# A change to a kernel

A Trainium2 kernel in raw Bass. Each change is traced through the code before it is run; then its result is given, and at the end why.

## The inputs

From the reference program:

~~~python
D_MODEL = 1024
BATCH = 1
SEQ = 128
DEPTH = 1
DEC_BATCH = 1
DEC_SEQ = 512
PAST_LEN = 256
GRID_W = 64
MIX_WIDTH = D_MODEL
ATTN_WIDTH = MIX_WIDTH // 2
N_HEADS = 8
HEAD_DIM = ATTN_WIDTH // N_HEADS
SGU_WIDTH = MIX_WIDTH - ATTN_WIDTH
SGU_GROUPS = 4
SGU_GROUP_DIM = SGU_WIDTH // SGU_GROUPS
CHUNK = 128
WIN_H_MAX = 8
WIN_W = 16
Q_BLOCK = 128
IN_WIDTH = 3 * ATTN_WIDTH + 2 * SGU_WIDTH
N_EXPERTS = 16
N_EXPERT_GROUPS = 4
EXPERTS_PER_GROUP = N_EXPERTS // N_EXPERT_GROUPS
TOP_K = 2
D_EXPERT = 256
EPS = 1e-6
NEG = -1e30
kernel_name = "hybrid_natten_sgu_moe_diffusion_step"
_drawn_inputs = setup_inputs
def setup_inputs(seed: int = 0) -> dict:
    key = jax.random.key(seed)
    ks = jax.random.split(key, 26)
    f32 = jnp.float32
    def nrm(k, shape, scale):
        return jax.random.normal(k, shape, f32) * scale
    D = D_MODEL
    kv_shape = (DEC_BATCH, DEPTH, PAST_LEN, N_HEADS, HEAD_DIM)
    return {
        "x_prompt": nrm(ks[0], (BATCH, SEQ, D), 1.0),
        "x_sample": nrm(ks[1], (DEC_BATCH, DEC_SEQ, D), 1.0),
        "cache_k": nrm(ks[2], kv_shape, 1.0),
        "cache_v": nrm(ks[3], kv_shape, 1.0),
        "c": nrm(ks[4], (DEC_BATCH, D), 1.0),
        "c_ctx": nrm(ks[5], (D,), 1.0),
        "w_ada": nrm(ks[6], (DEPTH, D, 6 * D), 0.5 * D ** -0.5),
        "b_ada": nrm(ks[7], (DEPTH, 6 * D), 0.02),
        "norm1_w": 1.0 + nrm(ks[8], (DEPTH, D), 0.02),
        "norm2_w": 1.0 + nrm(ks[9], (DEPTH, D), 0.02),
        "w_in": nrm(ks[10], (DEPTH, D, IN_WIDTH), D ** -0.5),
        "q_norm_w": 1.0 + nrm(ks[11], (DEPTH, HEAD_DIM), 0.02),
        "k_norm_w": 1.0 + nrm(ks[12], (DEPTH, HEAD_DIM), 0.02),
        "rpb": nrm(ks[13], (DEPTH, N_HEADS, 2 * WIN_H_MAX - 1, 2 * WIN_W - 1), 0.1),
        "w_sgu": nrm(ks[14], (DEPTH, SGU_GROUPS, CHUNK, CHUNK), CHUNK ** -0.5),
        "b_sgu": 1.0 + nrm(ks[15], (DEPTH, SGU_GROUPS, CHUNK), 0.1),
        "sgu_ln_w": 1.0 + nrm(ks[16], (DEPTH, SGU_GROUPS, SGU_GROUP_DIM), 0.02),
        "sgu_ln_b": nrm(ks[17], (DEPTH, SGU_GROUPS, SGU_GROUP_DIM), 0.02),
        "w_out": nrm(ks[18], (DEPTH, MIX_WIDTH, D), MIX_WIDTH ** -0.5),
        "w_router": nrm(ks[19], (D, N_EXPERTS), D ** -0.5),
        "b_router": nrm(ks[20], (N_EXPERTS,), 0.01),
        "w1": nrm(ks[21], (DEPTH, N_EXPERTS, D, D_EXPERT), D ** -0.5),
        "w3": nrm(ks[22], (DEPTH, N_EXPERTS, D, D_EXPERT), D ** -0.5),
        "w2": nrm(ks[23], (DEPTH, N_EXPERTS, D_EXPERT, D), D_EXPERT ** -0.5),
    }
def setup_inputs(seed=0):
    import zlib
    import numpy as np
    out = dict(_drawn_inputs(seed))
    spreads = {}
    factors = {'cache_k': 2.786,
     'norm1_w': 3.099,
     'q_norm_w': 29.331,
     'k_norm_w': 9.838,
     'rpb': 26.789,
     'sgu_ln_w': 22.547,
     'sgu_ln_b': 23.019,
     'norm2_w': 8.0,
     'b_sgu': 4.397,
     'b_router': 5.76}
    for name, (base, spread) in spreads.items():
        noise = np.random.default_rng([zlib.crc32(name.encode()), seed]).standard_normal(out[name].shape)
        drawn = base * np.exp(spread * noise) if base else spread * noise
        out[name] = __import__('jax').numpy.asarray(drawn.astype(out[name].dtype))
    for name, factor in factors.items():
        out[name] = (out[name] * factor).astype(out[name].dtype)
    return out
~~~

## The kernel

This version passes the check below. Parts that the changes do not touch are left out, as marked.

~~~python
from contextlib import ExitStack
import concourse.bass as bass
from concourse import mybir
F32 = mybir.dt.float32
F32R = mybir.dt.float32r
BF16 = mybir.dt.bfloat16
F16 = mybir.dt.float16
U32 = mybir.dt.uint32
I32 = mybir.dt.int32
ALU = mybir.AluOpType
ACT = mybir.ActivationFunctionType
X = mybir.AxisListType.X
P = 128
D = 1024
KD = D // P
GRID_W, GRID_H = 64, 8
HEADS, HD = 8, 64
AW = HEADS * HD
GROUPS = 4
TILES = 5
TOK = TILES * P
CTX, LAT = 0, 1
COLS = P // GRID_H
CACHE = 256
WIN_W, HALF_W = 16, 8
RPB_W = 2 * WIN_W - 1
RPB_H = 2 * GRID_H - 1
RPB_PAD = 16
RUN = (GRID_H - 1) * RPB_W + 3 * COLS
EXPERTS, EG, EPG = 16, 4, 4
DE = 256
MAX_BLOCKS = EXPERTS + 10
SHARED = EXPERTS // 2 - 1
POOL_TILES = 3
NEG = -1e30
EPS = 1e-6
CHUNK = KD * 512
RING = 4
COND = 32
LAT_DVE = 5
INNER, LEFT_EDGE, RIGHT_EDGE = 0, 3, 5
def build(nc, t_in, t_out):
    (x_prompt, x_sample, cache_kt, cache_v, c, c_ctx, w_ada, b_ada, norm1_w, norm2_w, w_in, q_norm_w,
     k_norm_w, rpb_runs, w_sgu_t, b_sgu, ln_w, ln_b, w_out, w_router, b_router, w1, w3, w2) = t_in
    y_prompt, y_sample, new_k, new_v = t_out
    ctx = ExitStack()
    with ctx:
        def sb(name, shape, dt=F32):
            return ctx.enter_context(nc.sbuf_tensor(name, shape, dt))
        def sb_both(name, n):
            with nc.sbuf_tensor(name, [P, n], F32) as plain:
                pass
            return plain, sb(name + "_r", [P, n], F32R)
        def sem(name):
            return ctx.enter_context(nc.semaphore(name))
        ada_rows = nc.dram_tensor("ada_rows", (6, 2, D), F32, kind="Internal").ap()
        h2_rows = nc.dram_tensor("h2_rows", (TOK, D), F32, kind="Internal").ap()
        slot_out = nc.dram_tensor("slot_out", (MAX_BLOCKS * P, D), F32, kind="Internal").ap()
# ... lines 59 to 69 left out
        hu, hu_r = sb_both("hu", KD * TOK + GROUPS * TOK)
# ... lines 71 to 81 left out
        x_sb = qk[:, :].rearrange("p (t n) -> p t n", t=TILES)
# ... lines 83 to 96 left out
        junk = xt[:, 0:D]
# ... lines 98 to 108 left out
        ada_s = sb("ada_s", [P, D])
        masks = {m: ada_s[:, i * P:(i + 1) * P] for i, m in enumerate(("left", "right", "from", "upto", "both"))}
        x1_part = [xt[:, D + s * 512:D + (s + 1) * 512] for s in range(2)]
        def sg_hi(j, t):
            if j < 3:
                return rs_r[:, j * TOK + t * P:j * TOK + (t + 1) * P]
            return rs_r[:, 3 * TOK:3 * TOK + P] if t == 0 else hu_r[:, 56 * P + (t - 1) * P:56 * P + t * P]
# ... lines 116 to 123 left out
        before = sb("before", [P, P], BF16)
# ... lines 125 to 127 left out
        at = [0]
        def cut(n, shape=None, dt=F32):
            a = small[:, at[0]:at[0] + n]
            at[0] += n
            a = a if dt == F32 else a.bitcast(dt)
            return a if shape is None else a.rearrange(shape[0], **shape[1])
        cond = cut(16, ("p (c k) -> p c k", dict(c=2)))
        fold = cut(2)
# ... lines 136 to 139 left out
        xss, xms, xr = cut(5), cut(5), cut(5)
# ... lines 141 to 156 left out
        def rcut(n):
            a = norms[:, r_at[0]:r_at[0] + n]
            r_at[0] += n
            return a
        banks = [ctx.enter_context(nc.psum_tensor(f"bank{i}", [P, 512], F32)) for i in range(8)]
        cond_in, small_in, norms_in, cache_in, slab_in = [sem(n) for n in (
            "cond_in", "small_in", "norms_in", "cache_in", "slab_in")]
        x_in = [sem(f"x_in{t}") for t in range(TILES)]
        ring_in = [sem(f"ring_in{s}") for s in range(RING)]
        zero_ready, slots_zeroed, bias_ready = sem("zero_ready"), sem("slots_zeroed"), sem("bias_ready")
        fold_ready, ada1_done, bias_zeroed, rows_ready = [sem(n) for n in (
            "fold_ready", "ada1_done", "bias_zeroed", "rows_ready")]
        ones_ready, n2_in, consts_ready, rstd_ready, norm_rstd_ready, n_rstd2 = [sem(n) for n in (
            "ones_ready", "n2_in", "consts_ready", "rstd_ready", "norm_rstd_ready", "n_rstd2")]
        silu_ready, ada_done, ada_copied, col_done, cols_ready = [sem(n) for n in (
            "silu_ready", "ada_done", "ada_copied", "col_done", "cols_ready")]
        ss_ready, ms_ready, xn_ready, xT_done, xT_act, xT_dve = [sem(n) for n in (
            "ss_ready", "ms_ready", "xn_ready", "xT_done", "xT_act", "xT_dve")]
        hi_free, hT_hi_ready, hT_val, hT_pool, hT_lo_ready, win_hi, win_lo, wout_hi, wout_lo = [sem(n) for n in (
            "hi_free", "hT_hi_ready", "hT_val", "hT_pool", "hT_lo_ready", "win_hi", "win_lo", "wout_hi", "wout_lo")]
# ... lines 177 to 198 left out
        back_in = [sem(f"back_in{t}") for t in range(TILES)]
        fin_first, fin_moe, fin_ready, fin_last, fin_out = [sem(n) for n in (
            "fin_first", "fin_moe", "fin_ready", "fin_last", "fin_out")]
        dve_step, pool_step, act_step = [sem(n) for n in ("dve_step", "pool_step", "act_step")]
        chunks = [(("in", 0), 0, 3), (("ada", 0), 1, None), (("ada", 1), 2, None), (("ada", 2), 1, None),
                  (("ada", 3), 2, None), (("in", 1), 1, 2), (("in", 2), 0, 3), (("in", 4), 1, 2), (("in", 3), 0, 3),
                  (("ada", 4), 1, None), (("ada", 5), 2, None), (("ada", 6), 0, None), (("ada", 7), 3, None),
                  (("ada", 8), 1, None), (("ada", 9), 2, None), (("ada", 10), 0, None), (("ada", 11), 3, None),
                  (("out", 0), 0, 3), (("out", 1), 1, 2)]
        slot_of = {key: slot for key, slot, _ in chunks}
        hi_slot = {key: hi for key, _, hi in chunks}
        nth_of = {key: sum(s == slot for _, s, _ in chunks[:n + 1]) for n, (key, slot, _) in enumerate(chunks)}
        def user_before(key, slot):
            for other, s, hi in reversed(chunks[:[c[0] for c in chunks].index(key)]):
                if slot in (s, hi):
                    return other
            return None
        ada_v = w_ada.rearrange("(p k) n -> p k n", k=KD)
        in_v = w_in.rearrange("(p k) n -> p k n", k=KD)
        out_v = w_out.rearrange("(k p) n -> p k n", k=KD)
        def tile_rows(prompt, sample, t):
            return prompt if t == 0 else sample[(t - 1) * P:t * P]
        proj = [(0, "q", t) for t in range(TILES)] + [(1, "k", t) for t in range(TILES)] \
# ... lines 222 to 231 left out
        def positions(ap, t):
            if t == 0:
                return ap[..., 0:P]
            return ap[..., P + t - 1:TOK:4]
# ... lines 236 to 239 left out
        def span(t):
            i = t - 1
            lo, hi = max(i - 1, 0), min(i + 1, 3)
            return lo, hi - lo + 1, (LEFT_EDGE if i == 0 else RIGHT_EDGE if i == 3 else INNER)
        def key_tiles(t):
            return 1 if t == 0 else span(t)[1] + 2
        def used(key):
            kind, j = key
            if kind == "ada":
                return (ada1_done, j + 1) if j < 4 else (ada_done, j // 4)
            if kind == "in":
                return proj_done, max(n for n, p in enumerate(proj) if p[0] == j) + 1
            return wout_done, TILES * (j + 1)
        TE = TILES * EXPERTS
# ... lines 254 to 274 left out
        block = ctx.enter_context(nc.Block())
        @block.sync
        def _(sp):
            def store_rows(g):
                sp.wait_ge(rows_ready, g + 1)
                for q in range(4):
                    v, half = 2 + 2 * g + q // 2, q % 2
                    sp.dma_start(ada_rows[v, :, half * 512:(half + 1) * 512],
                                 ada_s[32 * q:32 * q + 2, g * 512:(g + 1) * 512]).then_inc(row_out, 16)
            for t in range(TILES):
                sp.dma_start(x_sb[:, t, :], tile_rows(x_prompt, x_sample, t)).then_inc(x_in[t], 16)
            for key, slot, _ in chunks:
                kind, j = key
                if (kind, j) == ("ada", 4):
                    sp.wait_ge(zero_ready, 1)
                    fill = slot_out[EXPERTS * P:].rearrange("(p b) (v n) -> p (b v) n", p=P, n=256)
                    sp.dma_start(fill, zero[:].unsqueeze(1).to_broadcast((P, fill.shape[1], 256))).then_inc(
                        slots_zeroed, 16)
                last = user_before(key, slot)
                if last:
                    sp.wait_ge(*used(last))
                if (kind, j) == ("out", 0):
                    store_rows(0)
                    store_rows(1)
                src = {"ada": ada_v, "in": in_v, "out": out_v}[kind]
                sp.dma_start(ring[slot], src[:, :, 512 * j:512 * (j + 1)]).then_inc(ring_in[slot], 16)
            sp.wait_ge(wout_done, TILES)
            sp.wait_ge(bc_in, 96)
            for p in range(2):
                for v, src in enumerate((w1, w3)):
                    sp.dma_start(w13[p][:, v, :], src[p].rearrange("(p k) f -> p (k f)", k=KD)).then_inc(w13_in[p], 16)
            for t in range(TILES):
                sp.wait_ge(h2_ready, t + 1)
                sp.dma_start(h2_rows[t * P:(t + 1) * P], h2[t % 2]).then_inc(h2_out[t % 2], 16)
            sp.wait_ge(wout_done, 2 * TILES)
            for p in range(2):
                sp.dma_start(w2s[p], w2[p].rearrange("(p k) n -> p k n", k=2)).then_inc(w2_in[p], 16)
            sp.wait_ge(table_ready, 1)
            more = sp.value_load(ebi[0:1, 27:28], min_val=SHARED, max_val=MAX_BLOCKS // 2 - 1)
            def load(p, b):
                e = sp.value_load(ebi[0:1, bass.ds(b, 1)], min_val=0, max_val=EXPERTS - 1)
                for v, src in enumerate((w1, w3)):
                    sp.dma_start(w13[p][:, v, :], src[bass.ds(e, 1)].rearrange(
                        "e (p k) f -> p (e k f)", k=KD)).then_inc(w13_in[p], 16)
                return e
            def load2(p, e):
                sp.dma_start(w2s[p], w2[bass.ds(e, 1)].rearrange("e (p k) n -> p (e k) n", k=2)).then_inc(w2_in[p], 16)
            with sp.Fori(0, more) as i:
                for p in range(2):
                    sp.wait_ge(w13_done, 2 * i + p + 1)
                    e = load(p, 2 * i + p + 2)
                    sp.wait_ge(y_done, 2 * i + p + 1)
                    load2(p, e)
            for t in range(TILES):
                if t < POOL_TILES:
                    sp.wait_ge(fin_ready, t + 1)
                else:
                    sp.wait_ge(fin_last, t - POOL_TILES + 1)
                sp.dma_start(tile_rows(y_prompt, y_sample, t), y_fin[t]).then_inc(fin_out, 16)
            sp.wait_ge(fin_out, 16 * TILES)
        @block.gpsimd
        def _(pool):
            steps_done = [0]
            def link(ins):
                steps_done[0] += 1
                ins.then_inc(pool_step, 1)
                pool.wait_ge(pool_step, steps_done[0])
# ... lines 342 to 348 left out
            nc.gpsimd.affine_select(out=ident[:], in_=ones[:], pattern=[[-1, P]], compare_op=ALU.is_equal,
                                    fill=0.0, base=0, channel_multiplier=1).then_inc(consts_ready, 1)
            nc.gpsimd.affine_select(out=before[:], in_=ones_b[:], pattern=[[1, P]], compare_op=ALU.is_gt,
                                    fill=0.0, base=0, channel_multiplier=-1).then_inc(consts_ready, 1)
            pool.wait_ge(consts_ready, 3)
            for t in range(TILES):
                pool.wait_ge(ms_ready, t + 1)
                nc.gpsimd.tensor_tensor(xr[:, t:t + 1], xms[:, t:t + 1], mhalf[:, 0:1], ALU.pow).then_inc(rstd_ready, 1)
            pool.wait_ge(zero_ready, 1)
            pool.dma_start(qw, q_norm_w.partition_broadcast(P)).then_inc(norms_in, 16)
            pool.dma_start(kw, k_norm_w.partition_broadcast(P)).then_inc(norms_in, 16)
            pool.dma_start(lnw, ln_w.partition_broadcast(P)).then_inc(norms_in, 16)
            pool.dma_start(lnb, ln_b.partition_broadcast(P)).then_inc(norms_in, 16)
            pool.dma_start(bsg, b_sgu.partition_broadcast(P)).then_inc(norms_in, 16)
            pool.dma_start(wsT, w_sgu_t).then_inc(norms_in, 16)
            pool.dma_start(ckT, cache_kt).then_inc(cache_in, 16)
            pool.dma_start(cv, cache_v.rearrange("(t p) d -> p t d", p=P)).then_inc(cache_in, 16)
            pool.dma_start(wr_sb[:], w_router.rearrange("(p k) n -> p k n", k=KD)).then_inc(cache_in, 16)
            pool.dma_start(brt, b_router.partition_broadcast(P)).then_inc(cache_in, 16)
            pool.wait_ge(cols_ready, 2)
            pool.wait_ge(xT_act, TILES)
            pool.wait_ge(xT_dve, TILES)
            for k in range(LAT_DVE, KD):
                pool.wait_ge(hT_hi_ready, KD + k + 1)
                nc.gpsimd.tensor_scalar(hT[:, k, P:], hT[:, k, P:], colA[:, k, LAT:LAT + 1], colB[:, k, LAT:LAT + 1],
                                        ALU.mult, ALU.add).then_inc(hT_pool, 1)
            def mask(name, rel, side, src):
                first = GRID_H * COLS * rel
                link(nc.gpsimd.affine_select(
                    out=masks[name], in_=src, pattern=[[side * GRID_H, COLS], [0, GRID_H]],
                    compare_op=ALU.is_ge, fill=NEG,
                    base=(first + GRID_H * HALF_W + GRID_H - 1) if side > 0 else GRID_H * (HALF_W - 1) - first,
                    channel_multiplier=-side))
            pool.wait_ge(col_done, 2)
            mask("left", -1, 1, zero[:, 0:P])
            mask("right", 1, -1, zero[:, 0:P])
            mask("from", 0, 1, zero[:, 0:P])
            mask("upto", 0, -1, zero[:, 0:P])
            mask("both", 0, -1, masks["from"])
            for i, n in enumerate(rows):
                w = 4 if proj[n][1] == "gv" else HEADS
                pool.wait_ge(normed_ms, i + 1)
                nc.gpsimd.tensor_tensor(rsq[i % 2][:, 0:w], msq[i % 2][:, 0:w], mhalf[:, 0:w],
# ... lines 392 to 416 left out
            pool.wait_ge(row_out, 16 * 8)
            pool.wait_ge(scored, len(steps))
            pool.wait_ge(pv_done, len(steps))
            for cnd in range(2):
                pool.dma_start(g1b[:, cnd, :], ada_rows[2, cnd].partition_broadcast(P)).then_inc(g1_in, 16)
            for t in range(TILES):
                pool.dma_start(x_sb[:, t, :], tile_rows(x_prompt, x_sample, t)).then_inc(x_again, 16)
            pool.wait_ge(win_ready, len(steps) - HEADS)
            for cnd in range(2):
                for v in range(3):
                    pool.dma_start(bc[:, v, cnd, :], ada_rows[3 + v, cnd].partition_broadcast(P)).then_inc(bc_in, 16)
            for out, step, base, per_row in ((desc, -1, EXPERTS, 0), (iota_b, 1, 0, 0), (iota_p, 1, 0, 0),
                                             (first_slot, P, 0, 0), (next_blk, -P, P * (EXPERTS - 1), 0),
                                             (tokid, P, 0, 1)):
                nc.gpsimd.iota(out, pattern=[[step, out.shape[1]]], base=base, channel_multiplier=per_row,
                               allow_small_or_imprecise_dtypes=True).then_inc(bm_ready, 1)
            for t in range(TILES):
                pool.wait_ge(ms2_ready, t + 1)
                nc.gpsimd.tensor_tensor(xr[:, t:t + 1], xms[:, t:t + 1], mhalf[:, 0:1], ALU.pow).then_inc(n_rstd2, 1)
            pool.wait_ge(hot_b_ready, 1)
            nc.gpsimd.tensor_tensor(hot_bt.rearrange("p (t b) -> p t b", t=TILES),
# ... lines 438 to 443 left out
            def hold(i):
                nc.gpsimd.tensor_tensor(held[:, i:i + 1], mhalf[:, 0:1], mhalf[:, 0:1], ALU.mult)
            def gather(b, p):
                nc.gpsimd.tensor_copy(idx1[p], gidx[:, bass.ds(b, 1)]).then_inc(idx_ready, 1)
                pool.wait_ge(idx_ready, b + 1)
                hold(p)
                nc.gpsimd.indirect_dma_start(out=hg[p], out_offset=None, in_=h2_rows,
                                             in_offset=bass.IndirectOffsetOnAxis(ap=idx1[p], axis=0)
                                             ).then_inc(hg_in[p], 16)
# ... lines 453 to 466 left out
            for t in range(POOL_TILES):
                pool.wait_ge(fin_moe, t + 1)
                nc.gpsimd.tensor_tensor(y_fin[t], y_fin[t], x_sb[:, t, :], ALU.add).then_inc(fin_ready, 1)
        @block.scalar
        def _(act):
# ... lines 472 to 474 left out
                act.dma_start(bcol, b_ada[0:2 * D].rearrange("(v p k) -> p v k", p=P, k=KD)).then_inc(small_in, 16)
                act.dma_start(n1w, norm1_w.rearrange("(p k) -> p k", k=KD)).then_inc(small_in, 16)
            act.wait_ge(cond_in, 32)
            act.wait_ge(consts_ready, 3)
            nc.scalar.activation(silT[:, :, 0:2].rearrange("p k c -> p c k"), cond, ACT.Silu).then_inc(silu_ready, 1)
            def copy_xT(t):
                act.wait_ge(xT_done, t + 1)
                nc.scalar.activation(hT[:, 0:4, t * P:(t + 1) * P], banks[2 * (t % 3)][:].rearrange(
                    "p (k n) -> p k n", n=P), ACT.Copy).then_inc(xT_act, 1)
            for t in range(TILES):
                act.wait_ge(x_in[t], 16)
                if t:
                    act.wait_ge(ss_ready, t)
                nc.scalar.activation(junk, x_sb[:, t, :], ACT.Square, accum_out=xss[:, t:t + 1]).then_inc(ss_ready, 1)
            for t in range(TILES):
                copy_xT(t)
            def split_hi(key, piece, ready):
                if piece == 0:
                    act.wait_ge(ring_in[slot_of[key]], 16 * nth_of[key])
                    last = user_before(key, hi_slot[key])
                    if last:
                        act.wait_ge(*used(last))
                ks = slice(2 * piece, 2 * piece + 2)
                nc.scalar.activation(ring_r[hi_slot[key]][:, ks, :], ring[slot_of[key]][:, ks, :],
                                     ACT.Copy).then_inc(ready, 1)
            for piece in range(4):
                split_hi(("in", 0), piece, win_hi)
            act.wait_ge(cols_ready, 2)
            act.wait_ge(xT_dve, TILES)
            for cnd, ts in ((CTX, slice(0, P)), (LAT, slice(P, TOK))):
                for k in range(KD):
                    nc.scalar.activation(hT_hi[:, k, ts], hT[:, k, ts], ACT.Identity, scale=colA[:, k, cnd:cnd + 1],
                                         bias=colB[:, k, cnd:cnd + 1]).then_inc(hT_hi_ready, 1)
            for n, (_, kind, t) in enumerate(proj):
                out = banks[n % 4]
                act.wait_ge(proj_done, n + 1)
                i = row_no.get(n)
# ... lines 512 to 517 left out
                if kind in ("q", "k"):
                    nc.scalar.activation(sq[i % 2], out[:], ACT.Square).then_inc(raw_ready, 1)
                    nc.scalar.activation(raw[i % 2], out[:], ACT.Copy).then_inc(proj_out, 1)
                elif kind == "v":
# ... lines 522 to 536 left out
            def softmax(n):
# ... lines 538 to 546 left out
                if t:
                    w = span(t)[1] * P
                    nc.scalar.activation(probs[n % 2][:, 0:w], win[n % 2][:, 0:w], ACT.Exp, bias=nmax[:, n % 2:n % 2 + 1],
                                         accum_out=sums[:, t % 2, h, 0:1]).then_inc(act_step, 1)
                    src = banks[bank + 1][:, 0:CACHE]
                else:
                    src = banks[bank + 1][:, 0:P]
                nc.scalar.activation(probs[n % 2][:, w:nk * P], src, ACT.Exp, bias=nmax[:, n % 2:n % 2 + 1],
                                     accum_out=sums[:, t % 2, h, 1:2]).then_inc(exp_done, 1)
            def copy_pT(n):
                t, h = steps[n]
                k4 = min(key_tiles(t), 3)
                act.wait_ge(pT_done, n + 1)
                if n >= 2:
                    act.wait_ge(pv_done, n - 1)
                nc.scalar.activation(pT[n % 2][:, 0:k4, :], banks[4][:, 0:k4 * P].rearrange("p (j n) -> p j n", n=P),
                                     ACT.Copy).then_inc(pT_act, 1)
            def copy_aT(t):
                act.wait_ge(aT_done, t + 1)
                nc.scalar.activation(cat_r[:, 0:4, t * P:(t + 1) * P],
                                     banks[4][:].rearrange("p (j n) -> p j n", n=P), ACT.Copy).then_inc(aT_copied, 1)
            def round_sg(j):
                if j == 0:
                    act.wait_ge(sgu_out, TILES)
                row = catT[:, 4 + j, :]
                if j < 3:
                    nc.scalar.activation(rs_r[:, j * TOK:(j + 1) * TOK], row, ACT.Copy).then_inc(sg_hi_ready, 1)
                else:
                    nc.scalar.activation(sg_hi(j, 0), row[:, 0:P], ACT.Copy)
                    nc.scalar.activation(hu_r[:, 56 * P:60 * P], row[:, P:], ACT.Copy).then_inc(sg_hi_ready, 1)
# ... lines 577 to 590 left out
            for t in range(TILES):
                act.wait_ge(x1_ready, TILES + t + 1)
                nc.scalar.activation(junk, x_sb[:, t, :], ACT.Square, accum_out=xss[:, t:t + 1]).then_inc(ss2_ready, 1)
                act.wait_ge(ss2_ready, t + 1)
                act.wait_ge(h2T_done, t + 1)
# ... lines 596 to 604 left out
            def copy_hgT(b):
                act.wait_ge(hgT_done, b + 1)
                act.wait_ge(w13_done, b)
                nc.scalar.activation(hgT[:, 0:4, :], banks[4][:].rearrange("p (j n) -> p j n", n=P),
                                     ACT.Copy).then_inc(hgT_act, 1)
            def silu(b, p):
                act.wait_ge(w13_done, b + 1)
                act.wait_ge(hid_ready, b + 1)
                nc.scalar.activation(sil, banks[6 + p][:, 0:DE], ACT.Silu).then_inc(silu_done, 1)
            def store(b):
                act.wait_ge(y_done, b + 1)
                act.wait_ge(y_stored, 16 * (b + 1))
                nc.scalar.activation(y_sb[:, 0:512], banks[0][:], ACT.Copy).then_inc(y_act, 1)
                act.wait_ge(y_act, b + 1)
                act.wait_ge(y_dve, b + 1)
                act.dma_start(slot_out[bass.ds(b * P, P)], y_sb).then_inc(y_stored, 16)
# ... lines 621 to 643 left out
        def _(dve):
            done = [0]
            def link(ins):
                done[0] += 1
                ins.then_inc(dve_step, 1)
                dve.wait_ge(dve_step, done[0])
            V = nc.vector
            def copy_xT(t):
                dve.wait_ge(xT_done, t + 1)
                V.tensor_copy(hT[:, 4:8, t * P:(t + 1) * P], banks[2 * (t % 3) + 1][:].rearrange(
                    "p (k n) -> p k n", n=P)).then_inc(xT_dve, 1)
            dve.wait_ge(consts_ready, 3)
            V.tensor_reduce(fold, ident[:, :].rearrange("p (q c) -> p c q", c=32)[:, 0:2, :], X,
                            ALU.add).then_inc(fold_ready, 1)
            for t in range(TILES):
                dve.wait_ge(ss_ready, t + 1)
                V.tensor_scalar(xms[:, t:t + 1], xss[:, t:t + 1], 1.0 / D, EPS, ALU.mult, ALU.add).then_inc(ms_ready, 1)
                dve.wait_ge(rstd_ready, t + 1)
                V.tensor_scalar(x_sb[:, t, :], x_sb[:, t, :], xr[:, t:t + 1], None, ALU.mult).then_inc(xn_ready, 1)
                if t >= 2:
                    copy_xT(t - 2)
            copy_xT(TILES - 2)
            copy_xT(TILES - 1)
            def split_lo(key, piece, made, ready):
                dve.wait_ge(*made)
                ks = slice(2 * piece, 2 * piece + 2)
                slot = slot_of[key]
                V.tensor_tensor(ring_r[slot][:, ks, :], ring[slot][:, ks, :],
                                ring_r[hi_slot[key]][:, ks, :].bitcast(F32), ALU.subtract).then_inc(ready, 1)
            for piece in range(4):
                split_lo(("in", 0), piece, (win_hi, piece + 1), win_lo)
            dve.wait_ge(small_in, 32)
            for v in range(2):
                for half in range(2):
                    dve.wait_ge(ada1_done, 2 * v + half + 1)
                    if v and not half:
                        dve.wait_ge(col_done, v)
                    V.tensor_copy(ada_s[:, half * 512:(half + 1) * 512], banks[6 + half][:]).then_inc(ada_copied, 1)
                dve.wait_ge(col_done, v + 1)
                col = banks[5][:, 0:16].rearrange("p (k c) -> p k c", c=2)
                b = bcol[:, v, :].unsqueeze(2).to_broadcast((P, KD, 2))
                if v == 0:
                    V.tensor_tensor(colB, col, b, ALU.add).then_inc(cols_ready, 1)
                else:
                    link(V.tensor_tensor(colA, col, b, ALU.add))
                    link(V.tensor_scalar(colA, colA, 1.0, None, ALU.add))
                    V.tensor_tensor(colA, colA, n1w.unsqueeze(2).to_broadcast((P, KD, 2)), ALU.mult).then_inc(cols_ready, 1)
            dve.wait_ge(cols_ready, 2)
            dve.wait_ge(xT_act, TILES)
            dve.wait_ge(xT_dve, TILES)
            for k in range(KD):
                dve.wait_ge(hT_hi_ready, k + 1)
# ... lines 696 to 712 left out
            def norm_head(i):
# ... lines 714 to 727 left out
                else:
                    dve.wait_ge(raw_ready, i + 1)
                    link(V.tensor_reduce(ssq[i % 2], sq[i % 2].rearrange("p (h d) -> p h d", h=HEADS), X, ALU.add))
                    V.tensor_scalar(msq[i % 2], ssq[i % 2], 1.0 / HD, EPS, ALU.mult, ALU.add).then_inc(normed_ms, 1)
            def norm_tail(i):
                n = rows[i]
# ... lines 734 to 745 left out
            def copy_nT(i):
                _, kind, t = proj[rows[i]]
                dve.wait_ge(nT_done, i + 1)
                V.tensor_copy((qT if kind == "q" else kT)[:, :, t * P:(t + 1) * P],
                              banks[4 + i % 2][:].rearrange("p (j n) -> p j n", n=P)).then_inc(nT_copied, 1)
            def split_next(n):
                for i, piece in split_at.get(n, ()):
                    split_lo(("in", in_order[i]), piece, (win_hi, 4 * i + piece + 1), win_lo)
            for n, (_, kind, t) in enumerate(proj):
# ... lines 755 to 760 left out
                split_next(n)
            dve.wait_ge(proj_out, len(proj))
            for t in range(TILES):
                dve.wait_ge(sgu_done, t + 1)
# ... lines 765 to 768 left out
            def rest_sg(j):
                dve.wait_ge(sg_hi_ready, j + 1)
                if j < 3:
                    V.tensor_tensor(cat_r[:, 4 + j, :], catT[:, 4 + j, :], rs_r[:, j * TOK:(j + 1) * TOK].bitcast(F32),
                                    ALU.subtract).then_inc(sg_lo_ready, 1)
                else:
                    V.tensor_tensor(cat_r[:, 7, 0:P], catT[:, 7, 0:P], sg_hi(3, 0).bitcast(F32),
                                    ALU.subtract).then_inc(sg_lo_ready, 1)
                    V.tensor_tensor(cat_r[:, 7, P:], catT[:, 7, P:], hu_r[:, 56 * P:60 * P].bitcast(F32),
                                    ALU.subtract).then_inc(sg_lo_ready, 1)
            def rest_aT(t):
                if t == 0:
                    dve.wait_ge(bias_ready, 14)
                dve.wait_ge(aT_copied, t + 1)
                ts = slice(t * P, (t + 1) * P)
                V.tensor_tensor(att_lo[:, :, ts], banks[4][:].rearrange("p (j n) -> p j n", n=P),
                                cat_r[:, 0:4, ts].bitcast(F32), ALU.subtract).then_inc(aT_lo_ready, 1)
            def ada_group(g):
                dve.wait_ge(row_in, 16 * 8)
                dve.wait_ge(bias_ready, 14)
                dve.wait_ge(ada_done, g + 1)
                out = ada_s[:, g * 512:(g + 1) * 512]
                if g == 0:
                    V.tensor_tensor(out, banks[7][:], bias_q[g], ALU.add).then_inc(rows_ready, 1)
                    return
                dve.wait_ge(n2_in, 32)
                link(V.tensor_tensor(out, banks[7][:], bias_q[g], ALU.add))
                V.scalar_tensor_tensor(out[0:64], out[0:64], 1.0, n2_q[0:64], ALU.add,
                                       ALU.mult).then_inc(rows_ready, 1)
            def largest(n):
# ... lines 799 to 802 left out
                if t == 0:
                    link(V.tensor_reduce(m_ctx[:, p:p + 1], banks[bank + 1][:, 0:P], X, ALU.max))
                    V.tensor_scalar(nmax[:, p:p + 1], m_ctx[:, p:p + 1], -1.0, None, ALU.mult).then_inc(nmax_ready, 1)
                    return
                _, nt, piece = span(t)
# ... lines 808 to 816 left out
            def copy_pT(n):
                t, h = steps[n]
                nk = key_tiles(t)
                dve.wait_ge(pT_done, n + 1)
                if nk > 3:
                    if n >= 2:
                        dve.wait_ge(pv_done, n - 1)
                    V.tensor_copy(pT[n % 2][:, 3:nk, :], banks[5][:, 0:(nk - 3) * P].rearrange(
                        "p (j n) -> p j n", n=P)).then_inc(pT_dve, 1)
# ... lines 826 to 885 left out
            def b3(a, n, w):
                return a.rearrange("p (t e) -> p t e", t=n)
            def wide(a, n, w):
                return a.unsqueeze(2).to_broadcast((P, n, w))
# ... lines 890 to 899 left out
            def first_largest(hot, val, n, t1, best, order):
                v3, h3, o3 = b3(val, TILES, n), b3(hot, TILES, n), b3(t1, TILES, n)
                link(V.tensor_reduce(best, v3, X, ALU.max))
                link(V.tensor_tensor(o3, v3, wide(best, TILES, n), ALU.is_ge))
                link(V.tensor_tensor(o3, o3, order.unsqueeze(1).to_broadcast((P, TILES, n)), ALU.mult))
                link(V.tensor_reduce(best, o3, X, ALU.max))
                link(V.tensor_tensor(h3, o3, wide(best, TILES, n), ALU.is_equal))
# ... lines 907 to 964 left out
            def copy_hgT(b):
                dve.wait_ge(hgT_done, b + 1)
                if not (isinstance(b, int) and b == 0):
                    dve.wait_ge(w13_done, b)
                V.tensor_copy(hgT[:, 4:8, :], banks[5][:].rearrange("p (j n) -> p j n", n=P)).then_inc(hgT_dve, 1)
            def hidden(b, p):
                dve.wait_ge(silu_done, b + 1)
                V.tensor_tensor(hid[p], banks[6 + p][:, DE:2 * DE], sil, ALU.mult).then_inc(hid_ready, 1)
            def copy_hidT(b):
                dve.wait_ge(hidT_done, b + 1)
                V.tensor_copy(hidT, banks[3][:, 0:2 * P].rearrange("p (j n) -> p j n", n=P)).then_inc(hidT_ready, 1)
            def copy_y(b):
                dve.wait_ge(y_done, b + 1)
                dve.wait_ge(y_stored, 16 * (b + 1))
                V.tensor_copy(y_sb[:, 512:1024], banks[1][:]).then_inc(y_dve, 1)
# ... lines 980 to 994 left out
            for t in range(TILES):
# ... lines 996 to 1000 left out
                if t >= POOL_TILES:
                    dve.wait_ge(fin_moe, t + 1)
                    V.tensor_tensor(f, f, x_sb[:, t, :], ALU.add).then_inc(fin_last, 1)
        @block.tensor
        def _(pe):
            T = nc.tensor
            def arrived(key):
                slot = slot_of[key]
                pe.wait_ge(ring_in[slot], 16 * nth_of[key])
                return ring[slot]
            def three(out, lhs, rhs, start, stop):
                T.matmul(out, lhs[0], rhs[0], start=start, stop=False)
                T.matmul(out, lhs[0], rhs[1], start=False, stop=False)
                return T.matmul(out, lhs[1], rhs[0], start=False, stop=stop)
            def ada(j):
                w = arrived(("ada", j))
                if j >= 2:
                    pe.wait_ge(ada_copied, j - 1)
                for k in range(KD):
                    q = k % 4
                    ins = T.matmul(banks[6 + j % 2][32 * q:32 * (q + 1), :], silT[:, k, :], w[:, k, :],
                                   start=(k < 4), stop=(k >= 4))
                ins.then_inc(ada1_done, 1)
            pe.wait_ge(consts_ready, 3)
            pe.wait_ge(ones_ready, 4)
            for t in range(TILES):
                pe.wait_ge(xn_ready, t + 1)
                if t >= 3:
                    pe.wait_ge(xT_act, t - 2)
                    pe.wait_ge(xT_dve, t - 2)
                xrow = x_sb[:, t, :].rearrange("p (c k) -> p k c", k=KD)
                for k in range(KD):
                    ins = T.transpose(banks[2 * (t % 3) + k // 4][:, (k % 4) * P:(k % 4 + 1) * P], xrow[:, k, :],
                                      ident[:])
                ins.then_inc(xT_done, 1)
            pe.wait_ge(silu_ready, 1)
            pe.wait_ge(fold_ready, 1)
            for v in range(2):
                for half in range(2):
                    ada(2 * v + half)
                pe.wait_ge(ada_copied, 2 * v + 2)
                if v:
                    pe.wait_ge(cols_ready, v)
                for k in range(KD):
                    ins = T.matmul(banks[5][:, 2 * k:2 * k + 2], ada_s[:, :].rearrange(
                        "c (p k) -> c k p", k=KD)[:, k, :], fold, start=True, stop=True)
                ins.then_inc(col_done, 1)
            def norm_T(i):
                pe.wait_ge(raw_normed, i + 1)
                if i >= 2:
                    pe.wait_ge(nT_copied, i - 1)
                for j in range(4):
                    ins = T.transpose(banks[4 + i % 2][:, j * P:(j + 1) * P], raw[i % 2][:, j * P:(j + 1) * P], ident[:])
                ins.then_inc(nT_done, 1)
            for n, (col, kind, t) in enumerate(proj):
                key, i = ("in", col), in_order.index(col)
# ... lines 1057 to 1091 left out
            def ada_part(g, k):
                if k == 0 and g:
                    pe.wait_ge(rows_ready, g)
                for q in range(4):
                    w = arrived(("ada", 4 + 4 * g + q))
                    ins = T.matmul(banks[7][32 * q:32 * (q + 1), :], silT[:, k, :], w[:, k, :], start=(k == 0),
                                   stop=(k == KD - 1))
                if k == KD - 1:
                    ins.then_inc(ada_done, 1)
            def scores(n):
# ... lines 1102 to 1107 left out
                if t == 0:
                    T.matmul(banks[bank + 1][:, 0:P], q, kT[lo:lo + HD, hp, 0:P], start=True,
                             stop=True).then_inc(scored, 1)
                    return
                first, nt, _ = span(t)
                T.matmul(banks[bank][:, 0:nt * P], q, kT[lo:lo + HD, hp, (1 + first) * P:(1 + first + nt) * P],
                         start=True, stop=True)
                T.matmul(banks[bank + 1][:, 0:CACHE], q, ckT[lo:lo + HD, hp, :], start=True,
                         stop=True).then_inc(scored, 1)
            def prob_T(n):
                t, h = steps[n]
# ... lines 1119 to 1132 left out
            def dve_copies(n):
                return sum(key_tiles(steps[m][0]) > 3 for m in range(n + 1))
# ... lines 1135 to 1153 left out
            def att_T(t):
                pe.wait_ge(o_ready, t + 1)
                for j in range(4):
                    ins = T.transpose(banks[4][:, j * P:(j + 1) * P], o_row[:, j * P:(j + 1) * P], ident[:])
                ins.then_inc(aT_done, 1)
# ... lines 1159 to 1170 left out
            att_T(TILES - 1)
            pe.wait_ge(exp_done, len(steps))
            pe.wait_ge(aT_lo_ready, TILES)
            pe.wait_ge(sg_lo_ready, GROUPS + 1)
# ... lines 1175 to 1221 left out
            def token_T(b, p, half):
                pe.wait_ge(hg_in[p], 16 * (half + 1))
                if not (isinstance(b, int) and b == 0):
                    pe.wait_ge(hgT_act, b)
                    pe.wait_ge(hgT_dve, b)
                hrow = hg[p].rearrange("p (c k) -> p k c", k=KD)
                for k in range(KD):
                    ins = T.transpose(banks[4 + k // 4][:, (k % 4) * P:(k % 4 + 1) * P], hrow[:, k, :], ident[:])
                ins.then_inc(hgT_done, 1)
            def up(b, p, half):
                pe.wait_ge(hgT_act, b + 1)
                pe.wait_ge(hgT_dve, b + 1)
                pe.wait_ge(w13_in[p], 32 * (half + 1))
                if not (isinstance(b, int) and b == 0):
                    pe.wait_ge(hid_ready, b)
                for k in range(KD):
                    ins = T.matmul(banks[6 + p][:].rearrange("p (v n) -> p v n", v=2), hgT[:, k, :],
                                   w13[p][:, :, k * DE:(k + 1) * DE], start=(k == 0), stop=(k == KD - 1))
                ins.then_inc(w13_done, 1)
# ... lines 1241 to 1269 left out
_INS = ("x_prompt", "x_sample", "cache_kt", "cache_v", "c", "c_ctx", "w_ada", "b_ada", "norm1_w", "norm2_w", "w_in",
        "q_norm_w", "k_norm_w", "rpb_runs", "w_sgu_t", "b_sgu", "ln_w", "ln_b", "w_out", "w_router", "b_router", "w1",
        "w3", "w2")
_OUTS = (("y_prompt", (P, D)), ("y_sample", (4 * P, D)), ("new_k", (P, AW)), ("new_v", (P, AW)))
def kernel(x_prompt, x_sample, cache_k, cache_v, c, c_ctx, w_ada, b_ada, norm1_w, norm2_w, w_in, q_norm_w, k_norm_w,
# ... lines 1275 to 1278 left out
    def a(x, *shape):
        return np.ascontiguousarray(np.asarray(x).reshape(shape))
# ... lines 1281 to 1301 left out
    ins = [nc.dram_tensor(n, arrays[n].shape, mybir.dt.from_np(arrays[n].dtype), kind="ExternalInput").ap()
           for n in _INS]
    outs = [nc.dram_tensor(n, shape, F32, kind="ExternalOutput").ap() for n, shape in _OUTS]
# ... lines 1305 to 1307 left out
    def in_order(x):
        return np.ascontiguousarray(x.reshape(GRID_W, 2, -1).transpose(1, 0, 2))
# ... lines 1310 to 1312 left out
~~~

## The check

Each version is built for the chip and then run in the instruction-level simulator with its race detector on. The run must end, and the outputs must be finite and agree with the reference within bounds. A version can fail by a data race, a semaphore race, a deadlock, NaN or inf, wrong values, a read of memory that it has not written, or a refusal by the build. The simulator fills memory that was never written with NaN and refuses most reads of bytes that still belong to an earlier tile. The race detector takes semaphore waits and drains, with what follows from them, as order. Queue order serves between TensorE's matmuls and transposes, except in the row-tile case below; on another engine it does not order a compute instruction's write after an earlier compute instruction's read, whatever the distance. It also counts as data races, when nothing orders them, two engines on one PSUM bank and 32-partition quadrant, reads included; two matmuls from different row tiles of one tiling mode into one bank and quadrant; and two Pool instructions in which different Q7 cores both read or both write the same 16 partitions, the cores being counted from each operand's start partition. A wait on an engine's compute instruction covers its earlier compute instructions. Most reads of SBUF or PSUM bytes last written under another tensor's name are refused, padding included.

## Change 1, to the kernel above

~~~diff
--- before.py
+++ after.py
@@ -38,6 +38,7 @@
 RING = 4
 COND = 32
 LAT_DVE = 5
+X_FIRST, X_SECOND = (0, 1, 2), (3, 4)
 INNER, LEFT_EDGE, RIGHT_EDGE = 0, 3, 5
 def build(nc, t_in, t_out):
     (x_prompt, x_sample, cache_kt, cache_v, c, c_ctx, w_ada, b_ada, norm1_w, norm2_w, w_in, q_norm_w,
@@ -205,6 +206,7 @@
                   (("ada", 4), 1, None), (("ada", 5), 2, None), (("ada", 6), 0, None), (("ada", 7), 3, None),
                   (("ada", 8), 1, None), (("ada", 9), 2, None), (("ada", 10), 0, None), (("ada", 11), 3, None),
                   (("out", 0), 0, 3), (("out", 1), 1, 2)]
+        x_ahead = {("ada", 0): X_FIRST, ("ada", 2): X_SECOND}
         slot_of = {key: slot for key, slot, _ in chunks}
         hi_slot = {key: hi for key, _, hi in chunks}
         nth_of = {key: sum(s == slot for _, s, _ in chunks[:n + 1]) for n, (key, slot, _) in enumerate(chunks)}
@@ -281,10 +283,10 @@
                     v, half = 2 + 2 * g + q // 2, q % 2
                     sp.dma_start(ada_rows[v, :, half * 512:(half + 1) * 512],
                                  ada_s[32 * q:32 * q + 2, g * 512:(g + 1) * 512]).then_inc(row_out, 16)
-            for t in range(TILES):
-                sp.dma_start(x_sb[:, t, :], tile_rows(x_prompt, x_sample, t)).then_inc(x_in[t], 16)
             for key, slot, _ in chunks:
                 kind, j = key
+                for t in x_ahead.get(key, ()):
+                    sp.dma_start(x_sb[:, t, :], tile_rows(x_prompt, x_sample, t)).then_inc(x_in[t], 16)
                 if (kind, j) == ("ada", 4):
                     sp.wait_ge(zero_ready, 1)
                     fill = slot_out[EXPERTS * P:].rearrange("(p b) (v n) -> p (b v) n", p=P, n=256)
@@ -355,6 +357,7 @@
                 pool.wait_ge(ms_ready, t + 1)
                 nc.gpsimd.tensor_tensor(xr[:, t:t + 1], xms[:, t:t + 1], mhalf[:, 0:1], ALU.pow).then_inc(rstd_ready, 1)
             pool.wait_ge(zero_ready, 1)
+            pool.wait_ge(ring_in[slot_of["ada", 3]], 16 * nth_of["ada", 3])
             pool.dma_start(qw, q_norm_w.partition_broadcast(P)).then_inc(norms_in, 16)
             pool.dma_start(kw, k_norm_w.partition_broadcast(P)).then_inc(norms_in, 16)
             pool.dma_start(lnw, ln_w.partition_broadcast(P)).then_inc(norms_in, 16)
@@ -379,7 +382,7 @@
                     compare_op=ALU.is_ge, fill=NEG,
                     base=(first + GRID_H * HALF_W + GRID_H - 1) if side > 0 else GRID_H * (HALF_W - 1) - first,
                     channel_multiplier=-side))
-            pool.wait_ge(col_done, 2)
+            pool.wait_ge(col_done, 4)
             mask("left", -1, 1, zero[:, 0:P])
             mask("right", 1, -1, zero[:, 0:P])
             mask("from", 0, 1, zero[:, 0:P])
@@ -481,13 +484,15 @@
                 act.wait_ge(xT_done, t + 1)
                 nc.scalar.activation(hT[:, 0:4, t * P:(t + 1) * P], banks[2 * (t % 3)][:].rearrange(
                     "p (k n) -> p k n", n=P), ACT.Copy).then_inc(xT_act, 1)
-            for t in range(TILES):
-                act.wait_ge(x_in[t], 16)
-                if t:
-                    act.wait_ge(ss_ready, t)
-                nc.scalar.activation(junk, x_sb[:, t, :], ACT.Square, accum_out=xss[:, t:t + 1]).then_inc(ss_ready, 1)
-            for t in range(TILES):
-                copy_xT(t)
+            def squares(ts):
+                for t in ts:
+                    act.wait_ge(x_in[t], 16)
+                    if t:
+                        act.wait_ge(ss_ready, t)
+                    nc.scalar.activation(junk, x_sb[:, t, :], ACT.Square,
+                                         accum_out=xss[:, t:t + 1]).then_inc(ss_ready, 1)
+                for t in ts:
+                    copy_xT(t)
             def split_hi(key, piece, ready):
                 if piece == 0:
                     act.wait_ge(ring_in[slot_of[key]], 16 * nth_of[key])
@@ -499,6 +504,8 @@
                                      ACT.Copy).then_inc(ready, 1)
             for piece in range(4):
                 split_hi(("in", 0), piece, win_hi)
+            squares(X_FIRST)
+            squares(X_SECOND)
             act.wait_ge(cols_ready, 2)
             act.wait_ge(xT_dve, TILES)
             for cnd, ts in ((CTX, slice(0, P)), (LAT, slice(P, TOK))):
@@ -655,15 +662,15 @@
             dve.wait_ge(consts_ready, 3)
             V.tensor_reduce(fold, ident[:, :].rearrange("p (q c) -> p c q", c=32)[:, 0:2, :], X,
                             ALU.add).then_inc(fold_ready, 1)
-            for t in range(TILES):
-                dve.wait_ge(ss_ready, t + 1)
-                V.tensor_scalar(xms[:, t:t + 1], xss[:, t:t + 1], 1.0 / D, EPS, ALU.mult, ALU.add).then_inc(ms_ready, 1)
-                dve.wait_ge(rstd_ready, t + 1)
-                V.tensor_scalar(x_sb[:, t, :], x_sb[:, t, :], xr[:, t:t + 1], None, ALU.mult).then_inc(xn_ready, 1)
-                if t >= 2:
-                    copy_xT(t - 2)
-            copy_xT(TILES - 2)
-            copy_xT(TILES - 1)
+            def scaled(ts):
+                for t in ts:
+                    dve.wait_ge(ss_ready, t + 1)
+                    V.tensor_scalar(xms[:, t:t + 1], xss[:, t:t + 1], 1.0 / D, EPS, ALU.mult,
+                                    ALU.add).then_inc(ms_ready, 1)
+                    dve.wait_ge(rstd_ready, t + 1)
+                    V.tensor_scalar(x_sb[:, t, :], x_sb[:, t, :], xr[:, t:t + 1], None, ALU.mult).then_inc(xn_ready, 1)
+                for t in ts:
+                    copy_xT(t)
             def split_lo(key, piece, made, ready):
                 dve.wait_ge(*made)
                 ks = slice(2 * piece, 2 * piece + 2)
@@ -674,12 +681,13 @@
                 split_lo(("in", 0), piece, (win_hi, piece + 1), win_lo)
             dve.wait_ge(small_in, 32)
             for v in range(2):
+                scaled((X_FIRST, X_SECOND)[v])
                 for half in range(2):
                     dve.wait_ge(ada1_done, 2 * v + half + 1)
-                    if v and not half:
-                        dve.wait_ge(col_done, v)
+                    if v:
+                        dve.wait_ge(col_done, half + 1)
                     V.tensor_copy(ada_s[:, half * 512:(half + 1) * 512], banks[6 + half][:]).then_inc(ada_copied, 1)
-                dve.wait_ge(col_done, v + 1)
+                dve.wait_ge(col_done, 2 * v + 2)
                 col = banks[5][:, 0:16].rearrange("p (k c) -> p k c", c=2)
                 b = bcol[:, v, :].unsqueeze(2).to_broadcast((P, KD, 2))
                 if v == 0:
@@ -1023,7 +1031,7 @@
                 ins.then_inc(ada1_done, 1)
             pe.wait_ge(consts_ready, 3)
             pe.wait_ge(ones_ready, 4)
-            for t in range(TILES):
+            def x_T(t):
                 pe.wait_ge(xn_ready, t + 1)
                 if t >= 3:
                     pe.wait_ge(xT_act, t - 2)
@@ -1033,18 +1041,27 @@
                     ins = T.transpose(banks[2 * (t % 3) + k // 4][:, (k % 4) * P:(k % 4 + 1) * P], xrow[:, k, :],
                                       ident[:])
                 ins.then_inc(xT_done, 1)
-            pe.wait_ge(silu_ready, 1)
-            pe.wait_ge(fold_ready, 1)
+            def columns(j):
+                pe.wait_ge(ada_copied, j + 1)
+                if j == 2:
+                    pe.wait_ge(cols_ready, 1)
+                half = j % 2
+                part = ada_s[:, half * 512:(half + 1) * 512].rearrange("c (p k) -> c k p", k=KD)
+                for k in range(KD):
+                    ins = T.matmul(banks[5][64 * half:64 * half + 64, 2 * k:2 * k + 2], part[:, k, :], fold, start=True,
+                                   stop=True)
+                ins.then_inc(col_done, 1)
             for v in range(2):
+                for t in (X_FIRST, X_SECOND)[v]:
+                    x_T(t)
+                if v == 0:
+                    pe.wait_ge(silu_ready, 1)
+                    pe.wait_ge(fold_ready, 1)
                 for half in range(2):
                     ada(2 * v + half)
-                pe.wait_ge(ada_copied, 2 * v + 2)
-                if v:
-                    pe.wait_ge(cols_ready, v)
-                for k in range(KD):
-                    ins = T.matmul(banks[5][:, 2 * k:2 * k + 2], ada_s[:, :].rearrange(
-                        "c (p k) -> c k p", k=KD)[:, k, :], fold, start=True, stop=True)
-                ins.then_inc(col_done, 1)
+                    if v == 0 and half == 0:
+                        pe.wait_ge(xT_dve, len(X_FIRST))
+                    columns(2 * v + half)
             def norm_T(i):
                 pe.wait_ge(raw_normed, i + 1)
                 if i >= 2:
~~~

### Trace

**Step 1. The hunks.**
1. Constants `X_FIRST = (0,1,2)`, `X_SECOND = (3,4)`.
2. `x_ahead`: tiles 0–2 load before ("ada",0), tiles 3–4 before ("ada",2).
3. SP: the `x_sb` loads move into the chunk loop (`x_in[t]`).
4. Pool: new wait on `ring_in[2]` before the norm DMAs.
5. Pool: mask wait `col_done` 2 → 4 (`masks` live in `ada_s`).
6. ACT: `squares(ts)`, with `copy_xT` per group (`junk`, `xss`, banks 0, 2, 4).
7. ACT: both groups run after `split_hi(("in",0))`.
8. DVE: `scaled(ts)`, with `copy_xT` per group (banks 1, 3, 5).
9. DVE: `scaled` is called per `v`; new `col_done` waits.
10. PE: `x_T(t)`; `columns(j)` writes a 64-partition half of bank 5; four `col_done` increments; new `xT_dve >= 3` wait.

**Step 2. SP and ring counts.** The order is in0 (slot 0), x0–x2, ada0 (slot 1), ada1 (slot 2), x3, x4, then `ada1_done >= 1` and ada2, `ada1_done >= 2` and ada3, then in1. The x3 and x4 loads are issued ahead of the `user_before` wait, so they depend on nothing. Each tile has its own `x_in[t]`, waited at 16. `nth_of` is unchanged.

**Step 3. Pool's new wait.** ("ada",3) is the second chunk in slot 2, so the wait is `ring_in[2] >= 32`. PE's `arrived(("ada",3))` waits on the same value.

Can a third increment meet the wait? The next DMA into slot 2 is ("ada",5). SP issues it after `used(("in",3)`-side users`)`: walking back from ada5, ada4 is (1), in3 is (0,3), in4 is (1,2). So it waits for `proj_done` of in4. Those projections come after `hT_pool`, which Pool issues after this wait. PE's projection waits are left out (lines 1057–1091). ada3 itself is complete before PE's `ada(3)`, which precedes every projection, so 32 is reached only by ada1 and ada3.

Is there a cycle? Pool reaches the wait after five `rstd_ready` increments. ada3 needs `ada1_done >= 2`, which is PE's `ada(1)` in v=0 and needs nothing from Pool beyond `rstd_ready` 1–3. The wait can be met.

**Step 4. Running the schedule, v=0.**
- ACT: silu, `split_hi` ×4 (ring_in[0] ≥ 16), Square t=0,1,2, then `copy_xT` 0–2 on `xT_done` 1–3.
- DVE: fold, `split_lo` ×4 on `win_hi` 1–4, `small_in`, then `scaled(0,1,2)`: `xn_ready` 1–3, then copies on `xT_done` 1–3.
- PE: `x_T` 0–2 on `xn_ready` 1–3, then `ada(0)` into bank 6 (`ada1_done` 1). It waits `xT_dve >= 3`, which DVE gives without further need of PE. `columns(0)` waits `ada_copied >= 1`, which DVE gives after `ada1_done >= 1`. Then `ada(1)` and `columns(1)` on `ada_copied >= 2`, so `col_done` = 2.
- DVE waits `col_done >= 2` and writes `colB` (`cols_ready` 1).

**Step 5. Running the schedule, v=1.**
- ACT squares t=3,4 need only `x_in` and `ss_ready`.
- DVE `scaled(3,4)` gives `xn_ready` 4, 5 and waits `xT_done` 4, 5.
- PE `x_T(3)` waits `xT_act >= 1` and `xT_dve >= 1`; `x_T(4)` waits for 2 on each. All are already given.
- `ada(2)` waits `ada_copied >= 1`. `columns(2)` waits `ada_copied >= 3` and `cols_ready >= 1`. DVE's third copy waits `ada1_done >= 3` and `col_done >= 1`. `ada(3)` and `columns(3)` follow the same pattern with 4 and 2.
- `col_done` ends at 4, matching DVE's `2*1+2` and Pool's 4. Every wait has a reachable increment.

**Step 6. Bank 5.** `x_T(2)` writes banks 4 and 5. DVE's `copy_xT(2)` reads bank 5. Does `columns(0)` write it while DVE reads? `pe.wait_ge(xT_dve, len(X_FIRST))` orders it after the third DVE copy. Tiles 3 and 4 use `t % 3` = 0, 1, so banks 0–3; `x_T` does not transpose into bank 5 again.

`colB` reads all quadrants after `col_done >= 2`. `columns(2)` waits `cols_ready >= 1`, and `columns(3)` is issued after that same wait. `colA` reads after `col_done >= 4`. ACT's `copy_xT(2)` reads bank 4, which `columns` does not touch.

**Step 7. Banks 0–3, 6, 7.**
- `x_T(3)` overwrites banks 0, 1 after `xT_act >= 1` and `xT_dve >= 1`.
- `x_T(4)` overwrites banks 2, 3 after both reach 2.
- `ada(2)` and `ada(3)` overwrite banks 6, 7 after `ada_copied >= 1` and `>= 2`.
- DVE reads bank 6 while PE may write bank 7, which is a different bank.

The later projections into banks 0–3 sit in left-out lines. ACT's `hT_hi` writes follow its own copies and `xT_dve >= 5`, as before the change.

**Step 8. `ada_s`.** `columns(j)` reads columns `half*512..+512` after `ada_copied >= j+1`. In v=1 DVE overwrites half 0 after `col_done >= 1` and half 1 after `col_done >= 2`, each count being the reader of that half. DVE writing half 1 touches other bytes than `columns(0)` reads in half 0. The masks fill `ada_s[:, 0:640]` after `col_done >= 4`, which covers the last reader.

**Step 9. Values and legality of `columns`.** The old view gave feature `p*8 + k` on output partition p, for p in 0..127. In the new view, local p in 0..63 of half h is feature `512h + 8p + k`, on partition `64h + p`. That equals `8*(64h+p) + k`, the same map.

`part[:, k, :]` is [128, 64], `fold` is [128, 2], and the output is [64, 2] starting at partition 0 or 64. The Trainium skill, "TensorE: Matmul & The Clock Gate", allows tile positions at 0/32/64/96 with the column taken from the output's start partition. Both inputs start at partition 0, so all matmuls share one row tile. Every matmul has `start=True, stop=True`, so cleared written-bits do not matter and the data of other columns stay.

**Step 10. ACT neighbours.** The squares now follow `split_hi`. `junk` is `xt[:, 0:D]`, a tensor apart from `ring`. Its write-after-write is ordered by `ss_ready >= t`, for t=3 too. Square(t) reads `x_sb[:, t]` before DVE scales it in place: DVE waits `ss_ready >= t+1`. The `copy_xT` writes to `hT[:, 0:4]` and `hT[:, 4:8]` are disjoint. The definitions of `hT`, `ring` and `xt` are left out.

**Step 11. DVE neighbours and removed waits.**
- `xms` → Pool pow → `xr`: ordered by `ms_ready` and `rstd_ready`.
- `silu_ready` and `fold_ready` are still awaited before `ada(0)` and `columns(0)`.
- `cols_ready >= 1` is kept at j=2.
- The old `colB`/`colA` computation ran after all five DVE copies; `colA` still does.
- Readers of `hT` keep `xT_act >= 5` and `xT_dve >= 5` on Pool and DVE.
- The DVE in-place scale of `x_sb[:, t]` precedes PE's read through `xn_ready`.

**Step 12. Delayed Pool DMAs.** The `norms_in` and `cache_in` loads start later. Their readers wait on those counts in left-out lines, and the counts are unchanged. Printed PE and DVE lines up to `ada(1)` do not wait on either.

**Step 13. Weighing.** No cycle, unmet count, unordered access or index change was found in the printed lines. The riskiest new access is `columns(0)` writing bank 5 while DVE's `copy_xT(2)` may read it, closed by `pe.wait_ge(xT_dve, len(X_FIRST))`. Next comes the v=1 overwrite of `ada_s`, closed by `dve.wait_ge(col_done, half + 1)`. The remaining doubt lies in left-out aliasing and in the build's handling of the 64-column matmul. The forecast is a pass.

Verdict before the run: it passes the check (chance of passing: 85 in 100).

### Result

The version failed with a data race.

~~~text
RaceCondition: Single-core race (core 0)
READ(hu) without proper synchronization with prior op WRITE(hu) which is Activation instruction #18, but this READ is only synchronized with Activation instructions through #17.
Prior Instruction I-508 : ACT Activation wait:S[xT_done]>=4 out=[dt.float32@hu_set+384:[[7680, 128], [640, 4], [1, 128]]] in=[dt.float32@bank0_set:[[512, 128], [1, 512]], 0, 1, 0] func=ActivationFunctionType.Copy  update:S[xT_act]++1
Current Instruction I-521 : ACT Activation out=[dt.float32r@big_r_set+16512:[[21504, 128], [1, 512]]] in=[dt.float32@hu_set+128:[[7680, 128], [1, 512]], dt.float32@small_set+43:[[400, 128], [1, 1]], dt.float32@small_set+59:[[400, 128], [1, 1]], 0] func=ActivationFunctionType.Identity  update:S[hT_hi_ready]++1
~~~

## Trying a fix

The message says that ACT's `hT_hi` activation (I-521) reads `hu`, which holds `hT`, while ACT's `copy_xT(3)` (I-508, instruction #18, `xT_done` >= 4) may still be writing it; order reaches only #17, `Square` of tile 4. Before the change `split_hi` followed the five copies, so DVE's waits on `win_hi` covered them and handed that order back through `cols_ready`. Moving `squares(X_FIRST)` and `squares(X_SECOND)` behind `split_hi` removed this. DVE's `ss_ready` waits now reach #17, and PE's `xT_act` waits reach only the first two copies. `xT_dve` counts DVE's copies alone. Tile 4's copy has the same gap. ACT must wait for its own five copies once, before the loop that reads them; Pool and DVE already wait on `xT_act` at `TILES`.

~~~diff
--- before.py
+++ after.py
@@ -507,4 +507,5 @@
             squares(X_FIRST)
             squares(X_SECOND)
+            act.wait_ge(xT_act, TILES)
             act.wait_ge(cols_ready, 2)
             act.wait_ge(xT_dve, TILES)
~~~

The wait orders all five ACT copies before every `hT_hi` read, and each of the five increments comes from an earlier ACT instruction, so the count is exact and no cycle arises: `copy_xT(4)` needs only `xT_done` 5, which PE gives without `hT_hi`. No memory is added. The remaining risk is another order that the moved splits used to carry, in left-out lines or aliases; the printed Pool and DVE readers have their own waits. A pass is likely. Chance of passing: 86 in 100.

The patched version passed the check.

The run confirms that waiting for ScalarE's own five copies removes the race and that no other fault remains under this check; the patched version was not run on a chip. This cures the fault and keeps the whole change. It orders a little more than the data needs: the CTX activations read only tile 0's columns, yet also wait for `copy_xT(3)` and `copy_xT(4)` to complete, as they did before the change. A wait between the CTX and the LAT activations would cover the same writes; that form was not run.

## Why change 1 failed

Outside TensorE, the check stated above takes only waits and drains as order, so a ScalarE read of what ScalarE wrote needs a wait that covers the write or an explicit drain between the two.

Harm on a chip is unclear and not run. The Trainium skill, "VectorE: DVE Perf Modes", reports stale same-engine reads between consecutive instructions, a ScalarE accumulator case included. Here the pair is not consecutive: nine activations lie between (`copy_xT(4)` and eight CTX).

The trace in hindsight. Step 7 went wrong: "ACT's `hT_hi` writes follow its own copies and `xT_dve >= 5`, as before the change." It took ScalarE's issue order as completion order and closed on likeness to the passing code.

The printed lines just before the `hT_hi` loop show two waits, `cols_ready` and `xT_dve`, and none on `xT_act`. Asking what ordered that read before would have led to the chain. Step 10 noted "The squares now follow `split_hi`" without seeing that the move takes the copies out of it. Step 11 listed `hT` readers "on Pool and DVE" and left out ScalarE. Step 13 then reported no unordered access in the printed lines and placed the remaining doubt in left-out aliasing and the 64-column matmul, though the unordered pair was printed and the patched version passed with both unchanged.

Three smaller slips: step 3's mention of `("in",3)` is garbled, though its result, ("in",4), is right. Step 3 also says that PE needs nothing from Pool beyond `rstd_ready` 1–3, but PE waits `consts_ready >= 3` as well; Pool gives those increments before its new wait, so no cycle follows. Step 7's overlap of bank 6 reads with bank 7 writes no longer arises, since `columns(j)` waits `ada_copied >= j + 1` before the next `ada`.

To carry over. When blocks are reordered on one engine other than TensorE, list each buffer that the engine accesses more than once with at least one write, and find the semaphore chain that ordered each such pair before. A chain through another engine covers only instructions issued no later than the one it waits on, so accesses moved past that instruction lose that cover and, outside TensorE, need another wait or drain, unless one already orders them.
